# A change to a kernel

A Trainium2 kernel in Tile. Each change is traced through the code before it is run; then its result is given, and at the end why.

## The inputs

From the reference program:

~~~python
D_MODEL = 4096
BATCH = 1
SEQ = 256
DEPTH = 1
MIX_WIDTH = D_MODEL
ML_HEADS = 8
ML_DV = MIX_WIDTH // 2 // ML_HEADS
ML_DQK = ML_DV // 2
ML_WIDTH = ML_HEADS * ML_DV
ML_QK_WIDTH = ML_HEADS * ML_DQK
ML_CHUNK = 64
ML_CONV = 4
NSA_HEADS = 16
NSA_HD = (MIX_WIDTH - ML_WIDTH) // NSA_HEADS
NSA_GROUPS = 4
NSA_HPG = NSA_HEADS // NSA_GROUPS
NSA_WIDTH = NSA_HEADS * NSA_HD
NSA_KV_WIDTH = NSA_GROUPS * NSA_HD
CMP_STRIDE = 16
CMP_LEN = 2 * CMP_STRIDE
CMP_HIDDEN = 2 * NSA_HD
SEL_LEN = 64
SEL_TOPK = 16
SEL_QBLOCK = 64
WIN = 512
WIN_QBLOCK = 128
N_BRANCH = 3
REL_BUCKETS = 32
REL_MAX_DIST = 128
PLE_DIM = 256
EPS = 1e-6
NEG_INF = -1e30
FORCE_SCORE = 1e4
IN_SPLITS = (ML_QK_WIDTH, ML_QK_WIDTH, ML_WIDTH, ML_WIDTH, ML_WIDTH, ML_HEADS, ML_HEADS,
             NSA_WIDTH, NSA_KV_WIDTH, NSA_KV_WIDTH, NSA_KV_WIDTH, NSA_KV_WIDTH,
             NSA_KV_WIDTH, NSA_KV_WIDTH, NSA_HEADS * N_BRANCH, NSA_WIDTH)
IN_WIDTH = sum(IN_SPLITS)
_drawn_inputs = setup_inputs
def setup_inputs(seed: int = 0) -> dict:
    key = jax.random.key(seed)
    ks = jax.random.split(key, 20)
    L = DEPTH
    def nrm(k, shape, s):
        return s * jax.random.normal(k, shape, jnp.float32)
    return {
        'x': nrm(ks[0], (BATCH, SEQ, D_MODEL), 1.0),
        'p': nrm(ks[1], (DEPTH, BATCH, SEQ, PLE_DIM), 1.0),
        'norm_w': 1.0 + nrm(ks[2], (L, D_MODEL), 0.05),
        'w_in': nrm(ks[3], (L, D_MODEL, IN_WIDTH), D_MODEL ** -0.5),
        'ml_conv_w': nrm(ks[4], (L, ML_CONV, 2 * ML_QK_WIDTH), ML_CONV ** -0.5),
        'ml_i_bias': nrm(ks[5], (L, ML_HEADS), 0.1),
        'ml_f_bias': 3.0 + nrm(ks[6], (L, ML_HEADS), 0.5),
        'ml_head_norm_w': 1.0 + nrm(ks[7], (L, ML_HEADS, ML_DV), 0.05),
        'nsa_q_norm_w': 1.0 + nrm(ks[8], (L, NSA_HD), 0.05),
        'nsa_k_norm_w': 1.0 + nrm(ks[9], (L, N_BRANCH, NSA_HD), 0.05),
        'cmp_pe_k': nrm(ks[10], (L, CMP_LEN, NSA_HD), 0.1),
        'cmp_pe_v': nrm(ks[11], (L, CMP_LEN, NSA_HD), 0.1),
        'cmp_k_w1': nrm(ks[12], (L, CMP_LEN * NSA_HD, CMP_HIDDEN), (CMP_LEN * NSA_HD) ** -0.5),
        'cmp_k_w2': nrm(ks[13], (L, CMP_HIDDEN, NSA_HD), CMP_HIDDEN ** -0.5),
        'cmp_v_w1': nrm(ks[14], (L, CMP_LEN * NSA_HD, CMP_HIDDEN), (CMP_LEN * NSA_HD) ** -0.5),
        'cmp_v_w2': nrm(ks[15], (L, CMP_HIDDEN, NSA_HD), CMP_HIDDEN ** -0.5),
        'rel_bias': nrm(ks[16], (REL_BUCKETS, NSA_HEADS), 0.5),
        'w_out': nrm(ks[17], (L, MIX_WIDTH, D_MODEL), MIX_WIDTH ** -0.5),
        'ple_proj': nrm(ks[18], (L, PLE_DIM, D_MODEL), PLE_DIM ** -0.5),
        'ple_gate': nrm(ks[19], (L, D_MODEL, D_MODEL), D_MODEL ** -0.5),
    }
def setup_inputs(seed=0):
    import zlib
    import numpy as np
    out = dict(_drawn_inputs(seed))
    spreads = {}
    factors = {'ml_i_bias': 64.0,
     'ml_head_norm_w': 5.669,
     'nsa_q_norm_w': 8.0,
     'nsa_k_norm_w': 8.0,
     'cmp_pe_k': 8.0,
     'cmp_pe_v': 5.381,
     'rel_bias': 6.063}
    for name, (base, spread) in spreads.items():
        noise = np.random.default_rng([zlib.crc32(name.encode()), seed]).standard_normal(out[name].shape)
        drawn = base * np.exp(spread * noise) if base else spread * noise
        out[name] = __import__('jax').numpy.asarray(drawn.astype(out[name].dtype))
    for name, factor in factors.items():
        out[name] = (out[name] * factor).astype(out[name].dtype)
    return out
~~~

## The kernel

This version passes the check below.

~~~python
from collections import deque
from contextlib import ExitStack
import numpy as np
import concourse.bass as bass
import concourse.tile as tile
from concourse import mybir
from concourse._compat import with_exitstack
from concourse.masks import make_identity
F32 = mybir.dt.float32
F32R = mybir.dt.float32r
AF = mybir.ActivationFunctionType
OP = mybir.AluOpType
AX = mybir.AxisListType
S = 256
D = 4096
EPS = 1e-6
NEG = -1e30
NCMP = 15
HD = 128
COLS = {"kc": 10256, "vc": 10768, "ks": 11280, "vs": 11792, "kw": 12304, "vw": 12816}
COLS.update({f"nz{i}": 13376 + 512 * i for i in range(4)})
COLS.update({f"nq{i}": 8208 + 512 * i for i in range(4)})
COLS.update({f"mq{i}": 512 * i for i in range(2)})
COLS.update({f"mk{i}": 1024 + 512 * i for i in range(2)})
COLS.update({f"mv{i}": 2048 + 512 * i for i in range(4)})
COLS.update({f"mo{i}": 4096 + 512 * i for i in range(4)})
COLS.update({f"mz{i}": 6144 + 512 * i for i in range(4)})
ORDER = ["kc", "vc", "small", "ks", "kw", "vs", "vw",
         "nz0", "nq0", "nz1", "mz0", "nq1", "nz2", "mz1", "nq2", "nz3", "mz2", "nq3", "mz3",
         "mq0", "mk0", "mv0", "mv1", "mq1", "mk1", "mv2", "mv3", "mo0", "mo1", "mo2", "mo3"]
WIDE = [n for n in ORDER if n != "small"]
LOOK = 2
XN = (16, 19, 22, 25)
RAWB = 5
@with_exitstack
def hymba_block(ctx: ExitStack, tc: tile.TileContext, a, out: bass.AP):
    nc = tc.nc
    MM = nc.tensor.matmul
    cp = ctx.enter_context(tc.tile_pool(name="consts", bufs=1))
    wk = ctx.enter_context(tc.tile_pool(name="work", bufs=1))
    psp = ctx.enter_context(tc.tile_pool(name="psum", bufs=1, space=bass.MemoryType.PSUM))
    drp = ctx.enter_context(tc.tile_pool(name="dram", bufs=1, space=bass.MemoryType.DRAM))
    ctx.enter_context(tc.manual_schedule())
    def side(i, shape):
        return psp.tile(shape, F32, tag=f"sd{i}", name=f"sd{i}")
    def utile(shape):
        return wk.tile(shape, F32, tag="u", name="u", bufs=3)
    def sqtile(shape):
        return wk.tile(shape, F32, tag="sq", name="sq")
    def stile(shape):
        return wk.tile(shape, F32, tag="s", name="s", bufs=3)
    def pttile(shape):
        return wk.tile(shape, F32, tag="pt", name="pt", bufs=2)
    def small(shape, tag, bufs=2):
        return wk.tile(shape, F32, tag=tag, name=tag, bufs=bufs)
    def const(name, shape):
        t = cp.tile(shape, F32, name=name + "_c")
        nc.gpsimd.dma_start(t, a[name])
        return t
    nw = cp.tile([128, 32], F32, name="nw")
    nc.scalar.dma_start(nw, a["nw"])
    warm = utile([128, 512])
    nc.vector.memset(warm, 0.0)
    nc.scalar.activation(warm[:, 0:1], warm[:, 1:2], AF.Copy)
    wps = side(3, [128, 512])
    for _ in range(3):
        MM(wps, warm[:, 128:256], warm, start=True, stop=True)
    idn = cp.tile([128, 128], F32, name="idn")
    make_identity(nc, idn)
    epst = cp.tile([128, 1], F32, name="epst")
    nc.gpsimd.memset(epst, EPS)
    ones = cp.tile([8, 128], F32, name="ones")
    nc.gpsimd.memset(ones, 1.0)
    rel33 = cp.tile([33, 16], F32, name="rel33")
    nc.gpsimd.memset(rel33, NEG)
    nc.gpsimd.dma_start(rel33[0:32, :], a["rel"])
    qnw = const("qnw", [128, 1])
    knw = const("knw", [128, 3])
    pe = const("pe", [128, 2, 32])
    gb = const("gbias", [8, 2])
    mask01 = const("mask01", [128, 2, NCMP])
    future = const("future", [128, 128])
    fold = const("fold", [128, 64])
    cwt = const("convw", [128, 16, 4])
    hnw = const("hnw", [128, 16])
    w2 = const("w2", [128, 4, 128])
    rt = cp.tile([128, 2], F32, name="rt")
    cw = cp.tile([128, 3], F32, name="cw")
    biasc = cp.tile([128, 23, 16], F32, name="biasc")
    nc.gpsimd.memset(biasc[:, 15:23], NEG)
    gi = cp.tile([128, 2, 64], F32, name="gi")
    sg = cp.tile([128, 2, 48], F32, name="sg")
    kct = cp.tile([128, 4, NCMP], F32, name="kct")
    vcmp = cp.tile([128, 4, 128], F32, name="vcmp")
    mrow = cp.tile([8, 256], F32, name="mrow")
    gt = cp.tile([128, 3, 8], F32, name="gt")
    em = cp.tile([128, 2, 8], F32, name="em")
    hss = cp.tile([128, 2, 8], F32, name="hss")
    rr = cp.tile([128, 2, 8], F32, name="rr")
    rext_d = drp.tile([16, 128, 384], F32, name="rext_d")
    fifo, urgent = deque(), deque()
    done = set()
    def step():
        for queue in (urgent, fifo):
            while queue:
                try:
                    next(queue[0])
                    return True
                except StopIteration:
                    queue.popleft()
        return False
    def require(flag):
        n = 0
        while flag not in done:
            n += 1
            assert step() and n < 10000, flag
    def rsqrt(dst, src, n):
        nc.scalar.activation(dst, src, AF.Sqrt, scale=1.0 / n, bias=epst[0:dst.shape[0]])
        nc.vector.reciprocal(dst, dst)
    def scaled(dst, ps, t, eng):
        if eng:
            nc.scalar.activation(dst, ps, AF.Copy, scale=rt[:, t:t + 1])
        else:
            nc.vector.tensor_scalar(dst, ps, rt[:, t:t + 1], None, op0=OP.mult)
    nat = [None] * 4
    def t_rms():
        ssq = small([128, 2, 4], "ssq")
        for j in range(4):
            while f"xn{j}" not in done:
                yield
            for t in range(2):
                nc.scalar.activation(nat[j][:, t], nat[j][:, t], AF.Square, accum_out=ssq[:, t, j:j + 1])
                yield
        ss = small([128, 2], "ss")
        nc.vector.tensor_reduce(ss, ssq, axis=AX.X, op=OP.add)
        yield
        rsqrt(rt, ss, D)
        nc.vector.tensor_scalar(cw, knw, qnw[:, 0:1], HD ** -0.5, op0=OP.mult, op1=OP.mult)
        yield
    def t_tables():
        oh = sqtile([33, 864])
        nc.gpsimd.dma_start(oh, a["onehot"])
        for _ in range(4):
            yield
        p0 = side(0, [16, 384])
        MM(p0, rel33, oh[:, 0:384], start=True, stop=True)
        p1 = side(1, [128, 15, 16])
        for c in range(15):
            i0 = 384 + 128 - 16 * c - 31 + 255
            MM(p1[:, c, :], oh[:, i0:i0 + 128], rel33, start=True, stop=True)
            if c % 5 == 4:
                yield
        rext = stile([16, 384])
        nc.vector.tensor_copy(rext, p0)
        nc.gpsimd.dma_start(rext_d, rext[:, None, :].to_broadcast([16, 128, 384]))
        nc.vector.tensor_copy(biasc[:, 0:15], p1)
        yield
    def evac_u(ps, flag):
        u = utile([128, 2, 512])
        scaled(u[:, 0], ps[0], 0, True)
        scaled(u[:, 1], ps[1], 1, False)
        done.add(flag)
        return u
    def transposed(u, t):
        p = side(t, [128, 4, 128])
        for i in range(4):
            nc.tensor.transpose(p[:, i, :], u[:, t, i * 128:(i + 1) * 128], idn)
        return p
    held = {}
    def t_c(ps, flag, kv):
        u = evac_u(ps, flag)
        yield
        ct = wk.tile([128, 4, 256], F32, tag="qt", name="ct", bufs=2)
        held[f"c{kv}"] = ct
        pp = [transposed(u, 0), transposed(u, 1)]
        yield
        nc.scalar.activation(ct[:, :, 0:128], pp[0], AF.Copy)
        nc.vector.tensor_copy(ct[:, :, 128:256], pp[1])
        yield
    xq = [None] * 4
    def t_xp():
        for q in range(4):
            raw = utile([128, 8, 120])
            for kv in range(2):
                o = 16 * (q // 2)
                v = held[f"c{kv}"][:, :, o:o + 240].rearrange("p g (b l) -> p g b l", l=16)
                l0 = 8 * (q % 2)
                for g in range(4):
                    nc.vector.tensor_tensor(
                        raw[:, :, kv * 60 + g * 15:kv * 60 + (g + 1) * 15].rearrange("p l b -> p b l"),
                        v[:, g, :, l0:l0 + 8],
                        pe[:, kv, None, 8 * q:8 * q + 8].to_broadcast([128, 15, 8]), op=OP.add)
                yield
            xq[q] = wk.tile([128, 2, 8, 120], F32R, tag=f"nat{q}", name=f"xq{q}")
            nc.scalar.activation(xq[q][:, 0], raw, AF.Copy)
            nc.vector.tensor_sub(xq[q][:, 1], raw, xq[q][:, 0])
            done.add(f"xq{q}")
            yield
    def t_small(ps, flag):
        st = stile([128, 256])
        nc.vector.tensor_copy(st, ps[0][:, 0:256])
        done.add(flag)
        yield
        p = side(0, [128, 2, 64])
        for t in range(2):
            MM(p[:, t, :], st[:, t * 128:(t + 1) * 128], fold, start=True, stop=True)
        yield
        for t in range(2):
            scaled(gi[:, t], p[:, t], t, t == 0)
        yield
        nc.scalar.activation(sg, gi[:, :, 16:64], AF.Sigmoid)
        yield
        p = side(0, [8, 2, 256])
        for t in range(2):
            for k in range(2):
                nc.tensor.transpose(p[:, k, t * 128:(t + 1) * 128], gi[:, t, 8 * k:8 * k + 8], idn)
        yield
        rows = sqtile([8, 4, 256])
        li, xf, na, ft = (rows[:, k] for k in range(4))
        nc.scalar.activation(li, p[:, 0], AF.Identity, bias=gb[:, 0:1])
        nc.scalar.activation(xf, p[:, 1], AF.Identity, bias=gb[:, 1:2])
        nc.vector.scalar_tensor_tensor(na, xf, -1.0, xf, op0=OP.mult, op1=OP.min)
        nc.vector.tensor_scalar_min(xf, xf, 0.0)
        yield
        nc.scalar.activation(na, na, AF.Exp)
        nc.scalar.activation(na, na, AF.Ln, bias=1.0)
        yield
        nc.vector.tensor_sub(xf, xf, na)
        for t in range(2):
            c = slice(t * 128, (t + 1) * 128)
            nc.vector.tensor_tensor_scan(ft[:, c], ones, xf[:, c], 0.0, OP.mult, OP.add)
        yield
        nc.vector.tensor_sub(li, li, ft)
        nc.vector.tensor_tensor_scan(mrow[:, 0:128], li[:, 0:128], li[:, 0:128], 0.0, OP.max, OP.max)
        c0 = small([8, 1], "c0", 1)
        nc.vector.tensor_add(c0, ft[:, 127:128], mrow[:, 127:128])
        nc.vector.tensor_tensor_scan(mrow[:, 128:256], li[:, 128:256], li[:, 128:256], c0, OP.max, OP.max)
        yield
        gx = na[:, 0:128]
        nc.vector.tensor_scalar(gx, li[:, 0:128], ft[:, 127:128], None, op0=OP.add)
        nc.vector.tensor_add(ft, ft, mrow)
        yield
        p = side(1, [128, 5, 8])
        for i, src in enumerate((li[:, 0:128], gx, li[:, 128:256], ft[:, 0:128], ft[:, 128:256])):
            nc.tensor.transpose(p[:, i, :], src, idn[0:8, 0:8])
        yield
        nc.vector.tensor_copy(gt, p[:, 0:3, :])
        nc.scalar.activation(em, p[:, 3:5, :], AF.Exp, scale=-1.0)
        yield
    def normed(u):
        sq = sqtile([128, 8, 128])
        v = u.rearrange("p t (h d) -> p (t h) d", d=128)
        nc.scalar.activation(sq, v, AF.Square)
        yield
        ss = small([128, 8], "ss8")
        nc.vector.tensor_reduce(ss, sq, axis=AX.X, op=OP.add)
        yield
        nc.scalar.activation(ss, ss, AF.Sqrt, scale=1.0 / HD, bias=epst)
        yield
        nc.vector.reciprocal(ss, ss)
        nc.vector.tensor_tensor(v, v, ss[:, :, None].to_broadcast([128, 8, 128]), op=OP.mult)
        yield
    def t_k(ps, flag, br):
        u = evac_u(ps, flag)
        yield
        if br == 0:
            held["kT"] = wk.tile([128, 4, 2, 256], F32, tag="a", name="kT")
        kt = held["kT"]
        yield from normed(u)
        pp = [transposed(u, 0), transposed(u, 1)]
        yield
        nc.scalar.activation(kt[:, :, br, 0:128], pp[0], AF.Copy, scale=cw[:, br + 1:br + 2])
        nc.vector.tensor_scalar(kt[:, :, br, 128:256], pp[1], cw[:, br + 1:br + 2], None, op0=OP.mult)
        yield
    def t_v(ps, flag, br):
        if br == 0:
            held["v"] = wk.tile([128, 2, 2, 512], F32, tag="b", name="vsw")
        for t in range(2):
            scaled(held["v"][:, t, br], ps[t], t, t == 0)
        done.add(flag)
        yield
    def t_cmp(ps):
        hs = pttile([120, 512])
        nc.scalar.activation(hs, ps, AF.Silu)
        hp = sqtile([128, 2, 4, 128])
        nc.gpsimd.memset(hp, 0.0)
        yield
        p = side(0, [128, 4, 120])
        for c in range(4):
            nc.tensor.transpose(p[:, c, :], hs[:, c * 128:(c + 1) * 128], idn[0:120, 0:120])
        yield
        hk = stile([128, 2, 60])
        nc.vector.tensor_copy(hk, p[:, 0:2, 0:60])
        for h in range(4):
            for c in range(2):
                nc.vector.tensor_copy(hp[:, c, :, 32 * h:32 * h + NCMP],
                                      p[:, 2 + c, 60:120].rearrange("p (g b) -> p g b", b=NCMP))
            if h % 2:
                yield
        pk = side(1, [60, 128])
        pv = side(2, [128, 4, 128])
        for c in range(2):
            MM(pk, hk[:, c, :], w2[:, c, :], start=(c == 0), stop=(c == 1))
        for g in range(4):
            for c in range(2):
                MM(pv[:, g, :], hp[:, c, g, :], w2[:, 2 + c, :], start=(c == 0), stop=(c == 1))
        yield
        ss = small([128, 1], "ss1")
        kn = stile([60, 128])
        nc.scalar.activation(kn, pk, AF.Square, accum_out=ss[0:60])
        nc.scalar.activation(vcmp, pv, AF.Copy)
        yield
        rsqrt(ss[0:60], ss[0:60], HD)
        kn = stile([60, 128])
        nc.scalar.activation(kn, pk, AF.Copy, scale=ss[0:60, 0:1])
        yield
        p = side(3, [128, 60])
        nc.tensor.transpose(p, kn, idn[0:60, 0:60])
        yield
        nc.vector.tensor_scalar(kct, p.rearrange("p (g b) -> p g b", b=NCMP), cw[:, 0:1], None, op0=OP.mult)
        yield
    def t_nz(ps, flag, i):
        j = 2 + i // 2
        if i % 2 == 0:
            nat[j] = wk.tile([128, 2, 1024], F32, tag=f"nat{j}", name=f"y{j}")
        c = (i % 2) * 512
        for t in range(2):
            nc.scalar.activation(nat[j][:, t, c:c + 512], ps[t], AF.Silu, scale=rt[:, t:t + 1])
        done.add(flag)
        yield
    def t_nq(ps, flag, g):
        u = evac_u(ps, flag)
        yield
        yield from normed(u)
        pp = [transposed(u, 0), transposed(u, 1)]
        yield
        qt = wk.tile([128, 4, 256], F32, tag="qt", name="qt", bufs=2)
        nc.scalar.activation(qt[:, :, 0:128], pp[0], AF.Copy)
        nc.vector.tensor_copy(qt[:, :, 128:256], pp[1])
        tb = {}
        def load_tb(h):
            tb[h] = wk.tile([128, 256], F32, tag="tb", name="tb", bufs=3)
            nc.gpsimd.dma_start(tb[h], bass.AP(tensor=rext_d.tensor,
                                               offset=rext_d.offset + (4 * g + h) * 128 * 384 + 127,
                                               ap=[[383, 128], [1, 256]]))
        for h in range(2):
            load_tb(h)
        yield
        pc = side(0, [128, 8, NCMP])
        for t in range(2):
            for h in range(4):
                MM(pc[:, 4 * t + h, :], qt[:, h, t * 128:(t + 1) * 128], kct[:, g, :], start=True, stop=True)
        yield
        sc = small([128, 8, 32], "sc", 1)
        nc.gpsimd.memset(sc, 0.0)
        scv = sc[:, :, 0:NCMP]
        for t in range(2):
            nc.vector.tensor_tensor(scv[:, 4 * t:4 * t + 4], pc[:, 4 * t:4 * t + 4],
                                    biasc[:, 8 - 8 * t:23 - 8 * t, 4 * g:4 * g + 4].rearrange("p c h -> p h c"), op=OP.add)
        m8 = small([128, 8], "mx8")
        nc.vector.tensor_reduce(m8, scv, axis=AX.X, op=OP.max)
        nc.vector.tensor_tensor(scv, scv, m8[:, :, None].to_broadcast([128, 8, NCMP]), op=OP.subtract)
        yield
        nc.scalar.activation(scv, scv, AF.Exp)
        yield
        sm = small([128, 8], "sm8")
        nc.vector.tensor_reduce(sm, scv, axis=AX.X, op=OP.add)
        nc.vector.reciprocal(sm, sm)
        sg4 = sg.rearrange("p t (h b) -> p t h b", b=3)
        nc.vector.tensor_tensor(sm.rearrange("p (t h) -> p t h", t=2), sm.rearrange("p (t h) -> p t h", t=2),
                                sg4[:, :, 4 * g:4 * g + 4, 0], op=OP.mult)
        nc.vector.tensor_tensor(scv, scv, sm[:, :, None].to_broadcast([128, 8, NCMP]), op=OP.mult)
        for t in range(2):
            nc.vector.tensor_tensor(scv[:, 4 * t:4 * t + 4], scv[:, 4 * t:4 * t + 4],
                                    mask01[:, t, None, :].to_broadcast([128, 4, NCMP]), op=OP.mult)
        yield
        pp = side(1, [128, 2, 128])
        for t in range(2):
            nc.tensor.transpose(pp[:, t, :], sc[:, 4 * t:4 * t + 4, :].rearrange("p h c -> p (h c)"), idn)
        yield
        pct = small([128, 2, 128], "pct", 1)
        nc.vector.tensor_copy(pct, pp)
        o = [side(2, [128, 4, 128]), side(3, [128, 4, 128])]
        kt, v = held["kT"], held["v"]
        units = [(h, t) for h in range(4) for t in range(2)]
        sb, mx, sums, ptb, psd = {}, {}, {}, {}, {}
        def scores(i):
            h, t = units[i]
            n = 128 * (t + 1)
            psd[i] = side(0, [128, 2, n])
            MM(psd[i], qt[:, h, t * 128:(t + 1) * 128], kt[:, g, :, 0:n], start=True, stop=True)
            if t == 0 and h + 2 < 4:
                load_tb(h + 2)
        def bias_max(i):
            h, t = units[i]
            n = 128 * (t + 1)
            sb[i] = stile([128, 2, n])
            bias = tb[h] if t else tb[h][:, 128:256]
            nc.vector.tensor_tensor(sb[i], psd[i], bias[:, None, :].to_broadcast([128, 2, n]), op=OP.add)
            mx[i] = small([128, 2], "mx2", 3)
            nc.vector.tensor_reduce(mx[i], sb[i], axis=AX.X, op=OP.max, negate=True)
        def expo(i):
            sums[i] = small([128, 2], "sm2", 3)
            for b in range(2):
                nc.scalar.activation(sb[i][:, b], sb[i][:, b], AF.Exp, bias=mx[i][:, b:b + 1],
                                     accum_out=sums[i][:, b:b + 1])
        def coef(i):
            h, t = units[i]
            nc.vector.reciprocal(sums[i], sums[i])
            nc.vector.tensor_mul(sums[i], sums[i], sg4[:, t, 4 * g + h, 1:3])
        def scale(i):
            for b in range(2):
                nc.scalar.activation(sb[i][:, b], sb[i][:, b], AF.Copy, scale=sums[i][:, b:b + 1])
        def trans(i):
            h, t = units[i]
            psd[i] = side(1, [128, 2, t + 1, 128])
            for b in range(2):
                for s in range(t + 1):
                    nc.tensor.transpose(psd[i][:, b, s, :], sb[i][:, b, s * 128:(s + 1) * 128], idn)
        def copy_pt(i):
            h, t = units[i]
            ptb[i] = pttile([128, 2, t + 1, 128])
            nc.vector.tensor_copy(ptb[i], psd[i])
        def pv(i):
            h, t = units[i]
            MM(o[t][:, h, :], pct[32 * h:32 * h + NCMP, t, :], vcmp[32 * h:32 * h + NCMP, g, :],
               start=True, stop=False)
            for b in range(2):
                for s in range(t + 1):
                    MM(o[t][:, h, :], ptb[i][:, b, s, :], v[:, s, b, g * 128:(g + 1) * 128],
                       start=False, stop=(b == 1 and s == t))
        def at(f, i):
            if 0 <= i < 8:
                f(i)
        for i in range(11):
            at(scores, i)
            at(scale, i - 2)
            at(expo, i - 1)
            at(copy_pt, i - 3)
            yield
            at(coef, i - 1)
            at(bias_max, i)
            at(trans, i - 2)
            at(pv, i - 3)
            yield
        y = nat[2 + g // 2]
        for t in range(2):
            yc = y[:, t, (g % 2) * 512:(g % 2) * 512 + 512]
            nc.vector.tensor_tensor(yc, o[t].rearrange("p h d -> p (h d)"), yc, op=OP.mult)
        yield
    def t_mqk(ps, flag, k, j):
        u = evac_u(ps, flag)
        yield
        pp = [transposed(u, 0), transposed(u, 1)]
        c = utile([128, 4, 259])
        nc.gpsimd.memset(c[:, :, 0:3], 0.0)
        yield
        nc.scalar.activation(c[:, :, 3:131], pp[0], AF.Copy)
        nc.vector.tensor_copy(c[:, :, 131:259], pp[1])
        yield
        acc = sqtile([128, 4, 256])
        for h in range(4):
            w = cwt[:, 8 * k + 4 * j + h]
            nc.vector.tensor_scalar(acc[:, h], c[:, h, 0:256], w[:, 0:1], None, op0=OP.mult)
            for i in range(1, 4):
                nc.vector.scalar_tensor_tensor(acc[:, h], c[:, h, i:i + 256], w[:, i:i + 1], acc[:, h],
                                               op0=OP.mult, op1=OP.add)
            yield
        r = wk.tile([128, 4, 256], F32, tag="qt", name="mqk", bufs=2)
        nc.scalar.activation(r, acc, AF.Silu)
        held[f"m{k}"] = r
        yield
    def t_mv(ps, flag, j):
        if j % 2 == 0:
            held["mv"] = wk.tile([128, 2, 4, 257], F32, tag="b", name="mv")
            nc.gpsimd.memset(held["mv"][:, :, :, 256:257], 1.0)
        for t in range(2):
            scaled(held["mv"][:, t, 2 * (j % 2):2 * (j % 2) + 2, 0:256],
                   ps[t].rearrange("p (h d) -> p h d", d=256), t, t == 0)
        done.add(flag)
        yield
    def t_mlstm(j):
        q, k, v = held["m0"], held["m1"], held["mv"]
        for hl in range(4):
            h = 4 * j + hl
            mb = side(0, [128, 2, 128])
            MM(mb.rearrange("p a b -> p (a b)"), idn[0:8, h:h + 1].to_broadcast([8, 128]), mrow, start=True, stop=True)
            ps = side(1, [128, 3, 128])
            MM(ps[:, 0:2, :].rearrange("p a b -> p (a b)"), k[:, hl, 0:128], q[:, hl, :], start=True, stop=True)
            MM(ps[:, 2, :], k[:, hl, 128:256], q[:, hl, 128:256], start=True, stop=True)
            yield
            w = stile([128, 3, 128])
            tm = stile([128, 2, 128])
            nc.vector.tensor_tensor(tm, mb, future[:, None, :].to_broadcast([128, 2, 128]), op=OP.add)
            nc.scalar.activation(w[:, 1], mb[:, 1], AF.Exp, bias=gt[:, 1, h:h + 1], scale=-1.0)
            yield
            nc.scalar.activation(w[:, 0], tm[:, 0], AF.Exp, bias=gt[:, 0, h:h + 1], scale=-1.0)
            nc.scalar.activation(w[:, 2], tm[:, 1], AF.Exp, bias=gt[:, 2, h:h + 1], scale=-1.0)
            yield
            sc = pttile([128, 3, 128])
            nc.vector.scalar_tensor_tensor(sc, ps, 128 ** -0.5, w, op0=OP.mult, op1=OP.mult)
            yield
            n = [side(2, [128, 257]), side(3, [128, 257])]
            MM(n[0], sc[:, 0], v[:, 0, hl, :], start=True, stop=True)
            MM(n[1], sc[:, 1], v[:, 0, hl, :], start=True, stop=False)
            MM(n[1], sc[:, 2], v[:, 1, hl, :], start=False, stop=True)
            yield
            y = nat[h // 4]
            dn = small([128, 2], "dn")
            for t in range(2):
                den = n[t][:, 256:257]
                d = dn[:, t:t + 1]
                nc.vector.tensor_tensor(d, den, em[:, t, h:h + 1], op=OP.max)
                nc.vector.scalar_tensor_tensor(d, den, -1.0, d, op0=OP.mult, op1=OP.max)
            nc.vector.reciprocal(dn, dn)
            for t in range(2):
                yc = y[:, t, (h % 4) * 256:(h % 4) * 256 + 256]
                nc.vector.scalar_tensor_tensor(yc, n[t][:, 0:256], dn[:, t:t + 1], yc, op0=OP.mult, op1=OP.mult)
            yield
            jk = stile([128, 2, 256])
            for t in range(2):
                nc.scalar.activation(jk[:, t], n[t][:, 0:256], AF.Square, scale=dn[:, t:t + 1],
                                     accum_out=hss[:, t, h:h + 1])
            yield
        hs = slice(4 * j, 4 * j + 4)
        rsqrt(rr[:, :, hs], hss[:, :, hs], 256)
        yield
    def t_mz(ps, flag, j):
        if j % 2 == 0:
            nat[j // 2] = wk.tile([128, 2, 1024], F32, tag=f"nat{j // 2}", name=f"y{j // 2}")
        c = (j % 2) * 512
        for t in range(2):
            nc.scalar.activation(nat[j // 2][:, t, c:c + 512], ps[t], AF.Silu, scale=rt[:, t:t + 1])
        done.add(flag)
        yield
    def t_mo(ps, flag, j):
        u = utile([128, 2, 512])
        for t in range(2):
            nc.scalar.activation(u[:, t], ps[t], AF.Sigmoid, scale=rt[:, t:t + 1])
        done.add(flag)
        yield
        for t in range(2):
            for h in (2 * j, 2 * j + 1):
                yc = nat[h // 4][:, t, (h % 4) * 256:(h % 4) * 256 + 256]
                nc.vector.scalar_tensor_tensor(yc, yc, rr[:, t, h:h + 1], u[:, t, (h % 2) * 256:(h % 2) * 256 + 256],
                                               op0=OP.mult, op1=OP.mult)
        yield
    sh, sl = [None] * 8, [None] * 8
    def new_stat(c):
        sh[c] = wk.tile([128, 4, 256], F32R, tag=f"sh{c}", name=f"sh{c}")
        sl[c] = wk.tile([128, 4, 256], F32R, tag=f"sl{c}", name=f"sl{c}")
    def t_stat(chunks, weighted):
        def trans(c, col0, gate, flag):
            src, o = nat[col0 // 1024], col0 % 1024
            pp = [side(2 * (c % 2) + half, [128, 2, 256]) for half in range(2)]
            for i in range(4):
                for t in range(2):
                    k = o + i * 128
                    nc.tensor.transpose(pp[i // 2][:, i % 2, t * 128:(t + 1) * 128], src[:, t, k:k + 128], idn)
            return pp
        def split(pp, c, col0, gate, flag):
            new_stat(c)
            for half in range(2):
                p = pp[half]
                if col0 // 128 in weighted:
                    for i in range(2):
                        k = 2 * half + i
                        wc = hnw[:, col0 // 128 + k:col0 // 128 + k + 1]
                        nc.scalar.activation(sh[c][:, k], p[:, i], AF.Copy, scale=wc)
                        nc.vector.scalar_tensor_tensor(sl[c][:, k], p[:, i], wc, sh[c][:, k],
                                                       op0=OP.mult, op1=OP.subtract)
                else:
                    hs = slice(2 * half, 2 * half + 2)
                    nc.scalar.activation(sh[c][:, hs], p, AF.Copy)
                    nc.vector.tensor_sub(sl[c][:, hs], p, sh[c][:, hs])
            done.add(flag)
        last = None
        for ch in chunks:
            while ch[2] not in done:
                yield
            pp = trans(*ch)
            if last:
                split(*last)
            last = (pp, *ch)
            yield
        split(*last)
        yield
    units = []
    def gemm_unit(src, mm, pre=None, post=None, narrow=False):
        units.append(dict(src=src, mm=mm, pre=pre, post=post, narrow=narrow))
    ngroup = [0]
    evq = []
    def wide_group(name, w, stat_flag, post, marks=None, after=None):
        flag = f"ev_{name}"
        box = {}
        prev = evq[-2] if len(evq) >= 2 else None
        evq.append(flag)
        def start():
            if prev:
                require(prev)
            box["ps"] = [psp.tile([128, 512], F32, tag=f"mm{t}", name=f"mm{t}", bufs=2) for t in range(2)]
        for u in range(16):
            def mm_end(hi, lo):
                for t in range(2):
                    for j in range(2):
                        for n, (s, m) in enumerate(((sh, hi), (sl, hi), (sh, lo))):
                            MM(box["ps"][t], s[7][:, 2 + j, t * 128:(t + 1) * 128], m[:, j, :], start=False,
                               stop=(j == 1 and n == 2))
            def mm(hi, lo, u=u):
                if u == 15 and name == "g7":
                    return mm_end(hi, lo)
                for j in range(2):
                    c, k = divmod(2 * u + j, 4)
                    first, last = (u == 0 and j == 0), (u == 15 and j == 1)
                    for s, m, st in ((sh, hi, first), (sl, hi, False)):
                        for t in range(2):
                            MM(box["ps"][t], s[c][:, k, t * 128:(t + 1) * 128], m[:, j, :], start=st, stop=False)
                    for t in range(2):
                        MM(box["ps"][t], sh[c][:, k, t * 128:(t + 1) * 128], lo[:, j, :], start=False, stop=last)
            def pre(u=u):
                if u == 0:
                    start()
                if stat_flag and u % 2 == 0:
                    require(f"{stat_flag}{u // 2}")
            def fin(u=u):
                if marks and u % 2:
                    done.add(f"{marks}{u // 2}")
                if u == 15:
                    post(box["ps"], flag)
            gemm_unit(w[u], mm, pre, fin)
            if after:
                after(u)
    def add(*gens):
        fifo.extend(gens)
    xraw = {}
    def split_x(k):
        c, kk = divmod(k, 4)
        if kk == 0:
            new_stat(c)
        x = xraw[c][:, kk]
        nc.scalar.activation(sh[c][:, kk], x, AF.Copy, scale=nw[:, k:k + 1])
        nc.vector.scalar_tensor_tensor(sl[c][:, kk], x, nw[:, k:k + 1], sh[c][:, kk],
                                       op0=OP.mult, op1=OP.subtract)
    def p1_post(name):
        kind, i = name[:2], name[2:]
        i = int(i) if i.isdigit() else 0
        def post(ps, flag):
            if name == "kc":
                add(t_c(ps, flag, 0))
            elif name == "vc":
                add(t_c(ps, flag, 1), t_xp())
            elif name in ("ks", "kw"):
                add(t_k(ps, flag, int(name == "kw")))
                if name == "kw":
                    add(t_tables())
            elif name in ("vs", "vw"):
                add(t_v(ps, flag, int(name == "vw")))
            elif kind == "nz":
                urgent.append(t_nz(ps, flag, i))
            elif kind == "nq":
                add(t_nq(ps, flag, i))
            elif kind in ("mq", "mk"):
                add(t_mqk(ps, flag, int(kind == "mk"), i))
            elif kind == "mv":
                add(t_mv(ps, flag, i))
                if i % 2:
                    add(t_mlstm(i // 2))
            elif kind == "mz":
                urgent.append(t_mz(ps, flag, i))
            elif kind == "mo":
                add(t_mo(ps, flag, i))
                ch = [(c, (c * 512 + 2048) % 4096, f"p1_{c}", f"y{c}") for c in range(8)]
                if i == 2:
                    add(t_stat(ch[:7], range(16)))
                if i == 3:
                    add(t_stat(ch[7:], range(16)))
        return post
    def small_group():
        flag = "ev_small"
        box = {}
        prev = evq[-2]
        evq.append(flag)
        def pre():
            require(prev)
            box["ps"] = [psp.tile([128, 512], F32, tag=f"mm{t}", name=f"mm{t}", bufs=2) for t in range(2)]
        for u in range(4):
            def mm(hi, lo, u=u):
                for j in range(8):
                    c, k = divmod(8 * u + j, 4)
                    MM(box["ps"][0][:, 0:256], hi[:, j], sh[c][:, k], start=(u == 0 and j == 0), stop=False)
                    MM(box["ps"][0][:, 0:256], hi[:, j], sl[c][:, k], start=False, stop=(u == 3 and j == 7))
            gemm_unit(a["w_small"][u], mm, pre if u == 0 else None,
                      (lambda: add(t_small(box["ps"], flag))) if u == 3 else None, narrow=True)
    cbox = {}
    def cmp_unit(u):
        def pre():
            if u == 0:
                cbox["ps"] = side(3, [120, 512])
            if u % 4 == 0:
                require(f"xq{u // 4}")
        def mm(hi, lo):
            o = cbox["ps"]
            for j in range(2):
                l = 2 * u + j
                x = xq[l // 8]
                MM(o, x[:, 0, l % 8, :], hi[:, j, :], start=(l == 0), stop=False)
                MM(o, x[:, 1, l % 8, :], hi[:, j, :], start=False, stop=False)
                MM(o, x[:, 0, l % 8, :], lo[:, j, :], start=False, stop=(l == 31))
        gemm_unit(a["w1"][u], mm, pre, (lambda: add(t_cmp(cbox["ps"]))) if u == 15 else None)
    for name in ORDER:
        if name == "small":
            small_group()
        else:
            wide_group(name, a["w_in"][WIDE.index(name)], None, p1_post(name),
                       marks="p1_" if name == ORDER[-1] else None,
                       after=cmp_unit if name == "vw" else None)
    start2 = len(units)
    def load_x(n):
        held[f"x{n}"] = utile([128, 2, 512])
        nc.gpsimd.dma_start(held[f"x{n}"], a["x"][:, n * 512:(n + 1) * 512].rearrange("(t p) c -> p t c", p=128))
    def t_x1(ps, flag, n):
        if n % 2 == 0:
            nat[n // 2] = wk.tile([128, 2, 1024], F32, tag=f"nat{n // 2}", name=f"x1_{n // 2}")
        for t in range(2):
            nc.vector.tensor_add(nat[n // 2][:, t, (n % 2) * 512:(n % 2) * 512 + 512], ps[t], held[f"x{n}"][:, t])
        done.add(flag)
        if n + 2 < 8:
            load_x(n + 2)
        yield
    def p2_post(n):
        def post(ps, flag):
            add(t_x1(ps, flag, n))
            ch = [(c, c * 512, f"p2_{c}", f"r{c}") for c in range(8)]
            if n == 6:
                add(t_stat(ch[:7], ()))
            if n == 7:
                add(t_stat(ch[7:], ()))
        return post
    for n in range(8):
        wide_group(f"o{n}", a["w_out"][n], "y" if n == 0 else None, p2_post(n), marks="p2_" if n == 7 else None)
    pbox = {}
    def proj_unit(n):
        def mm(hi, lo):
            ps = [side(2 * (n % 2) + t, [128, 512]) for t in range(2)]
            ph, pl = held["ph"], held["pl"]
            for t in range(2):
                tk = slice(t * 128, (t + 1) * 128)
                for j in range(2):
                    MM(ps[t], ph[:, j, tk], hi[:, j, :], start=(j == 0), stop=False)
                    MM(ps[t], pl[:, j, tk], hi[:, j, :], start=False, stop=False)
                    MM(ps[t], ph[:, j, tk], lo[:, j, :], start=False, stop=(j == 1))
            pbox[n] = ps
        gemm_unit(a["ple_proj"][n], mm, (lambda: require("r7")) if n == 0 else None)
    def t_p():
        pr = pttile([128, 2, 256])
        nc.gpsimd.dma_start(pr, a["p"])
        yield
        ph = wk.tile([128, 2, 256], F32R, tag="a", name="ph")
        pl = wk.tile([128, 2, 256], F32R, tag="b", name="pl")
        nc.scalar.activation(ph, pr, AF.Copy)
        nc.vector.tensor_sub(pl, pr, ph)
        held["ph"], held["pl"] = ph, pl
        yield
    def t_out(ps, flag, n):
        u = utile([128, 2, 512])
        if n == 7:
            for t in range(2):
                for c in (slice(0, 256), slice(256, 512)):
                    nc.scalar.activation(u[:, t, c], ps[t][:, c], AF.Sigmoid)
                    nc.vector.tensor_tensor(u[:, t, c], u[:, t, c], pbox[n][t][:, c], op=OP.mult)
                    nc.vector.tensor_add(u[:, t, c], u[:, t, c], nat[3][:, t, 512 + c.start:512 + c.stop])
                nc.sync.dma_start(out[t * 128:(t + 1) * 128, n * 512:(n + 1) * 512], u[:, t])
            done.add(flag)
            return
        for t in range(2):
            nc.scalar.activation(u[:, t], ps[t], AF.Sigmoid)
        done.add(flag)
        yield
        for t in range(2):
            nc.vector.tensor_tensor(u[:, t], u[:, t], pbox[n][t], op=OP.mult)
            nc.vector.tensor_add(u[:, t], u[:, t], nat[n // 2][:, t, (n % 2) * 512:(n % 2) * 512 + 512])
            nc.gpsimd.dma_start(out[t * 128:(t + 1) * 128, n * 512:(n + 1) * 512], u[:, t])
            yield
    for n in range(8):
        wide_group(f"g{n}", a["ple_gate"][n], "r" if n == 0 else None,
                   lambda ps, flag, n=n: add(t_out(ps, flag, n)), after=lambda u, n=n: proj_unit(n) if u == 7 else None)
    raws, splits = {}, {}
    def load(n):
        if n < 16:
            c, k = n // 2, 2 * (n % 2)
            if k == 0:
                xraw[c] = utile([128, 4, 256])
            nc.sync.dma_start(xraw[c][:, k:k + 2], a["xt"][c, :, k:k + 2])
        raws[n] = wk.tile([128, 8, 64] if units[n]["narrow"] else [128, 2, 512], F32, tag="raw", name="raw", bufs=RAWB)
        if n == 0:
            for j in range(2):
                nc.sync.dma_start(raws[n][:, j], units[n]["src"][:, j])
        else:
            nc.sync.dma_start(raws[n], units[n]["src"])
        if n in XN:
            j = XN.index(n)
            nat[j] = wk.tile([128, 2, 1024], F32, tag=f"nat{j}", name=f"xn{j}")
            nc.sync.dma_start(nat[j], a["x"][:, j * 1024:(j + 1) * 1024].rearrange("(t p) c -> p t c", p=128))
    def split(n):
        r = raws.pop(n)
        if n == 0:
            hi = wk.tile([128, 2, 512], F32R, tag="whi", name="whi", bufs=LOOK + 1)
            lo = wk.tile([128, 2, 512], F32R, tag="wlo", name="wlo", bufs=LOOK + 1)
            for j in range(2):
                split_x(j)
                nc.scalar.activation(hi[:, j], r[:, j], AF.Copy)
                nc.vector.tensor_sub(lo[:, j], r[:, j], hi[:, j])
            splits[n] = (hi, lo)
            return
        if n < 16:
            split_x(2 * n)
            split_x(2 * n + 1)
        if n - 1 in XN:
            done.add(f"xn{XN.index(n - 1)}")
        if units[n]["narrow"]:
            hl = wk.tile([128, 8, 128], F32R, tag="whi", name="whl", bufs=LOOK + 1)
            nc.scalar.activation(hl[:, :, 0:64], r, AF.Copy)
            nc.vector.tensor_sub(hl[:, :, 64:128], r, hl[:, :, 0:64])
            splits[n] = (hl, None)
            return
        hi = wk.tile([128, 2, 512], F32R, tag="whi", name="whi", bufs=LOOK + 1)
        lo = wk.tile([128, 2, 512], F32R, tag="wlo", name="wlo", bufs=LOOK + 1)
        nc.scalar.activation(hi, r, AF.Copy)
        nc.vector.tensor_sub(lo, r, hi)
        splits[n] = (hi, lo)
    N = len(units)
    nload = 0
    while nload < RAWB:
        load(nload)
        nload += 1
    add(t_rms())
    for n in range(LOOK):
        split(n)
        load(nload)
        nload += 1
    for n in range(N):
        if n + LOOK < N:
            split(n + LOOK)
        if nload < N:
            load(nload)
            nload += 1
        if n == start2 + 4:
            add(t_p())
            load_x(0)
            load_x(1)
        un = units[n]
        if un["pre"]:
            un["pre"]()
        un["mm"](*splits.pop(n))
        if un["post"]:
            un["post"]()
        if n >= 3:
            step()
    while step():
        pass
def _bucket(dist):
    n = np.maximum(dist, 0)
    nf = np.maximum(n, 1).astype(np.float32)
    large = 16 + (np.log(nf / np.float32(16)) / np.float32(np.log(8.0)) * np.float32(16)).astype(np.int32)
    return np.where(n < 16, n, np.minimum(large, 31))
def _onehot():
    d = np.concatenate([255 - np.arange(384), np.arange(480) - 255])
    o = np.zeros((33, d.size), np.float32)
    o[np.where(d < 0, 32, _bucket(d)), np.arange(d.size)] = 1.0
    return o
def _blocks(w, cols, roll=0):
    k = w.shape[0]
    o = np.empty((len(cols), k // 256, 128, 2, 512), w.dtype)
    for g, c in enumerate(cols):
        b = w[:, c:c + 512]
        if roll:
            b = np.concatenate([b[roll:], b[:roll]])
        o[g] = b.reshape(k // 256, 2, 128, 512).transpose(0, 2, 1, 3)
    return o
def _layout(i):
    x = i["x"][0]
    w_in = i["w_in"][0]
    wide = [512 * n for n in range(8)]
    c = np.ascontiguousarray
    t = np.arange(256)[:, None]
    valid = (t >= 16 * np.arange(NCMP)[None] + 31).astype(np.float32)
    ar = {
        "x": c(x),
        "xt": c(x.T.reshape(8, 4, 128, 256).transpose(0, 2, 1, 3)),
        "w_in": _blocks(w_in, [COLS[n] for n in WIDE]),
        "w_out": _blocks(i["w_out"][0], wide, 2048),
        "ple_gate": _blocks(i["ple_gate"][0], wide),
        "ple_proj": _blocks(i["ple_proj"][0], wide)[:, 0],
        "p": c(i["p"][0, 0].T.reshape(2, 128, 256).transpose(1, 0, 2)),
        "w_small": c(np.concatenate([w_in[:, 8192:8208], w_in[:, 13328:13376]], 1)
                     .reshape(4, 8, 128, 64).transpose(0, 2, 1, 3)),
        "w1": c(np.concatenate([i["cmp_k_w1"][0], i["cmp_v_w1"][0]], 1)
                .reshape(16, 2, 128, 512).transpose(0, 2, 1, 3)),
        "w2": c(np.concatenate([i["cmp_k_w2"][0], i["cmp_v_w2"][0]], 0).reshape(4, 128, 128).transpose(1, 0, 2)),
        "nw": c(i["norm_w"][0].reshape(32, 128).T),
        "rel": c(i["rel_bias"]),
        "onehot": _onehot(),
        "qnw": c(i["nsa_q_norm_w"][0].reshape(128, 1)),
        "knw": c(i["nsa_k_norm_w"][0].T),
        "pe": c(np.stack([i["cmp_pe_k"][0].T, i["cmp_pe_v"][0].T], 1)),
        "gbias": c(np.stack([i["ml_i_bias"][0], i["ml_f_bias"][0]], 1)),
        "mask01": c(valid.reshape(2, 128, NCMP).transpose(1, 0, 2)),
        "future": np.where(np.arange(128)[:, None] > np.arange(128)[None], np.float32(-NEG), np.float32(0)),
        "fold": np.concatenate([np.eye(64, dtype=np.float32)] * 2),
        "convw": c(i["ml_conv_w"][0].reshape(4, 16, 128).transpose(2, 1, 0)),
        "hnw": c(i["ml_head_norm_w"][0].reshape(16, 128).T),
    }
    return ar
def kernel(**inputs):
    import concourse.bacc as _bacc
    from concourse.bass_utils import run_bass_kernel_spmd as _run
    arrays = _layout({n: np.asarray(v) for n, v in inputs.items()})
    nc = _bacc.Bacc("TRN2", target_bir_lowering=False, num_devices=1)
    args = {n: nc.dram_tensor(f"in_{n}", v.shape, mybir.dt.from_np(v.dtype), kind="ExternalInput").ap()
            for n, v in arrays.items()}
    out = nc.dram_tensor("out_x", (S, D), F32, kind="ExternalOutput").ap()
    with tile.TileContext(nc) as tc:
        hymba_block(tc, args, out)
    r = _run(nc, [{f"in_{n}": v for n, v in arrays.items()}], core_ids=[0])
    return r.results[0]["out_x"].reshape(1, S, D)
~~~

## The check

Each version is built for the chip and then run in the instruction-level simulator with its race detector on. The run must end, and the outputs must be finite and agree with the reference within bounds. A version can fail by a data race, a semaphore race, a deadlock, NaN or inf, wrong values, a read of memory that it has not written, or a refusal by the build. The simulator fills memory that was never written with NaN and refuses most reads of bytes that still belong to an earlier tile. Tile gives a tile its slot at its first write; tiles of one tag take their slots in the order in which the code first writes them, while other ready work may be reordered; a deadlock over slots is found when the kernel is built.

## Change 1, to the kernel above

~~~diff
--- before.py
+++ after.py
@@ -97,6 +97,7 @@
     em = cp.tile([128, 2, 8], F32, name="em")
     hss = cp.tile([128, 2, 8], F32, name="hss")
     rr = cp.tile([128, 2, 8], F32, name="rr")
+    mrow_d = drp.tile([8, 256], F32, name="mrow_d")
     rext_d = drp.tile([16, 128, 384], F32, name="rext_d")
     fifo, urgent = deque(), deque()
     done = set()
@@ -180,22 +181,18 @@
     xq = [None] * 4
     def t_xp():
         for q in range(4):
-            raw = utile([128, 8, 120])
+            xq[q] = wk.tile([128, 8, 120], F32, tag=f"nat{q}", name=f"xq{q}")
             for kv in range(2):
                 o = 16 * (q // 2)
                 v = held[f"c{kv}"][:, :, o:o + 240].rearrange("p g (b l) -> p g b l", l=16)
                 l0 = 8 * (q % 2)
                 for g in range(4):
                     nc.vector.tensor_tensor(
-                        raw[:, :, kv * 60 + g * 15:kv * 60 + (g + 1) * 15].rearrange("p l b -> p b l"),
+                        xq[q][:, :, kv * 60 + g * 15:kv * 60 + (g + 1) * 15].rearrange("p l b -> p b l"),
                         v[:, g, :, l0:l0 + 8],
                         pe[:, kv, None, 8 * q:8 * q + 8].to_broadcast([128, 15, 8]), op=OP.add)
                 yield
-            xq[q] = wk.tile([128, 2, 8, 120], F32R, tag=f"nat{q}", name=f"xq{q}")
-            nc.scalar.activation(xq[q][:, 0], raw, AF.Copy)
-            nc.vector.tensor_sub(xq[q][:, 1], raw, xq[q][:, 0])
             done.add(f"xq{q}")
-            yield
     def t_small(ps, flag):
         st = stile([128, 256])
         nc.vector.tensor_copy(st, ps[0][:, 0:256])
@@ -239,6 +236,7 @@
         gx = na[:, 0:128]
         nc.vector.tensor_scalar(gx, li[:, 0:128], ft[:, 127:128], None, op0=OP.add)
         nc.vector.tensor_add(ft, ft, mrow)
+        nc.gpsimd.dma_start(mrow_d, mrow)
         yield
         p = side(1, [128, 5, 8])
         for i, src in enumerate((li[:, 0:128], gx, li[:, 128:256], ft[:, 0:128], ft[:, 128:256])):
@@ -280,21 +278,24 @@
         done.add(flag)
         yield
     def t_cmp(ps):
-        hs = pttile([120, 512])
-        nc.scalar.activation(hs, ps, AF.Silu)
+        hs = pttile([128, 256])
+        for kv in range(2):
+            r = slice(64 * kv, 64 * kv + 60)
+            nc.scalar.activation(hs[r], ps[r], AF.Silu)
         hp = sqtile([128, 2, 4, 128])
         nc.gpsimd.memset(hp, 0.0)
         yield
-        p = side(0, [128, 4, 120])
+        p = side(0, [128, 4, 60])
         for c in range(4):
-            nc.tensor.transpose(p[:, c, :], hs[:, c * 128:(c + 1) * 128], idn[0:120, 0:120])
+            r = slice(64 * (c // 2), 64 * (c // 2) + 60)
+            nc.tensor.transpose(p[:, c, :], hs[r, (c % 2) * 128:(c % 2 + 1) * 128], idn[r, r])
         yield
         hk = stile([128, 2, 60])
-        nc.vector.tensor_copy(hk, p[:, 0:2, 0:60])
+        nc.vector.tensor_copy(hk, p[:, 0:2, :])
         for h in range(4):
             for c in range(2):
                 nc.vector.tensor_copy(hp[:, c, :, 32 * h:32 * h + NCMP],
-                                      p[:, 2 + c, 60:120].rearrange("p (g b) -> p g b", b=NCMP))
+                                      p[:, 2 + c, :].rearrange("p (g b) -> p g b", b=NCMP))
             if h % 2:
                 yield
         pk = side(1, [60, 128])
@@ -481,10 +482,19 @@
         yield
     def t_mlstm(j):
         q, k, v = held["m0"], held["m1"], held["mv"]
+        mbs = {}
+        def load_m(hl):
+            mbs[hl] = wk.tile([128, 2, 128], F32, tag="tb", name="mb", bufs=3)
+            nc.gpsimd.dma_start(mbs[hl], bass.AP(tensor=mrow_d.tensor, offset=mrow_d.offset + (4 * j + hl) * 256,
+                                                 ap=[[0, 128], [1, 256]]))
+        for hl in range(2):
+            load_m(hl)
+        yield
         for hl in range(4):
             h = 4 * j + hl
-            mb = side(0, [128, 2, 128])
-            MM(mb.rearrange("p a b -> p (a b)"), idn[0:8, h:h + 1].to_broadcast([8, 128]), mrow, start=True, stop=True)
+            mb = mbs.pop(hl)
+            if hl + 2 < 4:
+                load_m(hl + 2)
             ps = side(1, [128, 3, 128])
             MM(ps[:, 0:2, :].rearrange("p a b -> p (a b)"), k[:, hl, 0:128], q[:, hl, :], start=True, stop=True)
             MM(ps[:, 2, :], k[:, hl, 128:256], q[:, hl, 128:256], start=True, stop=True)
@@ -586,8 +596,8 @@
         split(*last)
         yield
     units = []
-    def gemm_unit(src, mm, pre=None, post=None, narrow=False):
-        units.append(dict(src=src, mm=mm, pre=pre, post=post, narrow=narrow))
+    def gemm_unit(src, mm, pre=None, post=None, kind="wide"):
+        units.append(dict(src=src, mm=mm, pre=pre, post=post, kind=kind))
     ngroup = [0]
     evq = []
     def wide_group(name, w, stat_flag, post, marks=None, after=None):
@@ -690,23 +700,22 @@
                     MM(box["ps"][0][:, 0:256], hi[:, j], sh[c][:, k], start=(u == 0 and j == 0), stop=False)
                     MM(box["ps"][0][:, 0:256], hi[:, j], sl[c][:, k], start=False, stop=(u == 3 and j == 7))
             gemm_unit(a["w_small"][u], mm, pre if u == 0 else None,
-                      (lambda: add(t_small(box["ps"], flag))) if u == 3 else None, narrow=True)
+                      (lambda: add(t_small(box["ps"], flag))) if u == 3 else None, kind="narrow")
     cbox = {}
     def cmp_unit(u):
         def pre():
             if u == 0:
-                cbox["ps"] = side(3, [120, 512])
+                cbox["ps"] = side(3, [128, 256])
             if u % 4 == 0:
                 require(f"xq{u // 4}")
-        def mm(hi, lo):
+        def mm(raw, _):
             o = cbox["ps"]
             for j in range(2):
                 l = 2 * u + j
-                x = xq[l // 8]
-                MM(o, x[:, 0, l % 8, :], hi[:, j, :], start=(l == 0), stop=False)
-                MM(o, x[:, 1, l % 8, :], hi[:, j, :], start=False, stop=False)
-                MM(o, x[:, 0, l % 8, :], lo[:, j, :], start=False, stop=(l == 31))
-        gemm_unit(a["w1"][u], mm, pre, (lambda: add(t_cmp(cbox["ps"]))) if u == 15 else None)
+                for kv in range(2):
+                    MM(o[64 * kv:64 * kv + 60], xq[l // 8][:, l % 8, 60 * kv:60 * kv + 60],
+                       raw[:, j, 256 * kv:256 * kv + 256], start=(l == 0), stop=(l == 31))
+        gemm_unit(a["w1"][u], mm, pre, (lambda: add(t_cmp(cbox["ps"]))) if u == 15 else None, kind="raw")
     for name in ORDER:
         if name == "small":
             small_group()
@@ -791,7 +800,7 @@
             if k == 0:
                 xraw[c] = utile([128, 4, 256])
             nc.sync.dma_start(xraw[c][:, k:k + 2], a["xt"][c, :, k:k + 2])
-        raws[n] = wk.tile([128, 8, 64] if units[n]["narrow"] else [128, 2, 512], F32, tag="raw", name="raw", bufs=RAWB)
+        raws[n] = wk.tile([128, 8, 64] if units[n]["kind"] == "narrow" else [128, 2, 512], F32, tag="raw", name="raw", bufs=RAWB)
         if n == 0:
             for j in range(2):
                 nc.sync.dma_start(raws[n][:, j], units[n]["src"][:, j])
@@ -817,7 +826,10 @@
             split_x(2 * n + 1)
         if n - 1 in XN:
             done.add(f"xn{XN.index(n - 1)}")
-        if units[n]["narrow"]:
+        if units[n]["kind"] == "raw":
+            splits[n] = (r, None)
+            return
+        if units[n]["kind"] == "narrow":
             hl = wk.tile([128, 8, 128], F32R, tag="whi", name="whl", bufs=LOOK + 1)
             nc.scalar.activation(hl[:, :, 0:64], r, AF.Copy)
             nc.vector.tensor_sub(hl[:, :, 64:128], r, hl[:, :, 0:64])
~~~

### Trace

1. Hunks in order.
- `mrow_d`: new DRAM tile [8, 256].
- `t_xp`: `xq[q]` becomes F32 [128, 8, 120] on tag `nat{q}`, written directly by the adds. The `u` staging tile, the hi/lo split and one `yield` go.
- `t_small`: GpSimd DMA `mrow` to `mrow_d`.
- `t_cmp`: `hs` [128, 256], Silu on partitions 0:60 and 64:124. `p = side(0, [128, 4, 60])` takes four transposes from those two partition ranges.
- `t_mlstm`: `mb` comes by broadcast DMA into tag `tb` (bufs 3), in place of a matmul into `sd0`. One `yield` added.
- `gemm_unit`: `narrow` becomes `kind`.
- `cmp_unit`: `cbox["ps"] = side(3, [128, 256])`, fp32 matmuls into two partition ranges, weights taken from the raw tile.
- `load` and `split`: `kind` tests; raw units skip the split.

2. `xq` contents. For kv 0..1 and g 0..3 the columns `kv * 60 + g * 15` run over 0, 15, 30, 45, 60, 75, 90, 105, each 15 wide, so all 120 columns of all 8 rows are written. `done.add(f"xq{q}")` now follows the second `yield`, after both kv halves are traced. Size is 8×120×4 = 3840 bytes, below the 8192 of tag `nat{q}`. Does the slot come free? The previous tile `xn{q}` is last read by `t_rms`, which is ahead in `fifo`, so it does.

3. `cmp_unit` accumulation. At l = 0, kv 0 writes partitions 0:60 (quadrants 0, 1) and kv 1 writes 64:124 (quadrants 2, 3), both with `start=True`, in the one bank of `sd3` (256 fp32 = 1 KiB). Does the second start clear the first group's bits? The Trainium skill, PSUM — Partial Sum Buffer, says that `first_mm` clears only the quadrants the matmul writes and that groups in different quadrants are independent. The groups share no quadrant. l = 15 accumulates in both, and l = 31 stops both. Both matmuls read operands from partitions 0:128, so they are column tiles of one row range, which may share a bank. Operands: lhsT [128, 60] F32, rhs [128, 256] F32, output starting at partition 0 or 64, a legal tile start. `w1` is concatenated k then v along axis 1, so `256 * kv` picks the matching weights. Values match the old diagonal blocks, now in plain fp32.

4. `raw` slots, bufs 5. At main-loop trip n the order is `split(n + 2)`, `load(n + 7)`, `mm(n)`: the prologue leaves `nload` at 7. Before the change raw m was released at `split(m)`, traced at trip m−2, so after `load(n + 7)` the live tiles were n+3..n+7, five. Now a cmp unit m holds its raw tile until `mm(m)` at trip m. The vw group starts at unit 16+16+4+16+16+16 = 84, and units alternate: 84 wide, 85 cmp, 86 wide, ..., 115 cmp.
- Trip 83: `split(85)` releases nothing; `load(90)` is traced with 85..89 unreleased. The sixth tile needs a release from `mm(85)` or `split(86)`, both traced later.
- Is that a cycle? `load(90)` sits on the sync queue, which issues only loads here. `split(86)` on ScalarE and VectorE needs raw 86 (loaded) and a `whi` slot. Cmp units take no `whi`, so the tiles in order are 82, 83, 84, 86: it needs `mm(82)` done. `mm(82)` needs only `split(82)`. No instruction of these depends on `load(90)`.
- Middle trips: at trip 99, `load(106)` is traced with 99, 101, 102..105 unreleased. `mm(99)` needs raw 99 and `xq`. `split(102)` at trip 100 needs raw 102, already loaded. The first reader of raw 106 is `split(106)` at trip 104, by which point 99, 101, 102 and 103 have their last readers traced ahead of it.
- General trip: at the first use of raw m (trip m−2 for wide, m for cmp) the tiles still held are at most m−1 (or m−2) and m, plus later loads.
The loads stall longer, but every needed release is traced before the consumer of the stalled load, so no cycle forms on in-order queues.

5. `t_cmp` Silu. `hs[0:60]` and `hs[64:124]` are written from exactly the partitions the matmuls wrote. Partitions 60:64 and 124:128 of `ps` and `hs` are never read. `idn[r, r]` with r = 64:124 is an identity block at the same partitions as `hs[r]`.

6. `t_cmp` transposes. The loop gives:
- c = 0: `hs[0:60, 0:128]` to `p[:, 0, :]`, bytes 0..240.
- c = 1: `hs[0:60, 128:256]` to bytes 240..480.
- c = 2: `hs[64:124, 0:128]` to bytes 480..720.
- c = 3: `hs[64:124, 128:256]` to bytes 720..960.
All four outputs cover partitions 0:128 of one tile of 960 bytes, one bank (`sd0`). The row position of a matmul is the start partition of its SBUF operands, so c = 0, 1 run on the row tile at 0 and c = 2, 3 on the row tile at 64, each with 60 rows. Before the change all four read `hs[0:120]` from partition 0, one row tile. Does anything order c = 1 against c = 2? They are adjacent on TensorE with no `yield` between them, they write disjoint columns, and they have no data dependency on each other. Tile gives these two TensorE instructions queue order only, and that is not enough across row tiles of one tiling mode writing one bank and quadrant. The same skill page on PSUM states that different row tiles may not access one bank at the same time, that software must synchronise them, and that two such writes raise the collision error.
One count needs resolving: `pv(i)` in the passing code also uses row starts `32 * h` into `o[t]`. There, each such matmul is followed by an accumulation into the same bytes `o[t][:, h, :]` by a full 128-row matmul, and is preceded by full-array matmuls or transposes. Two partial row tiles are never adjacent on disjoint columns there, though that alone does not show them ordered. The new c = 1, c = 2 pair is exactly that case: rows 0:60 and rows 64:124 occupy disjoint array rows and can run together. A possible incidental wait: c = 2 needs the second Silu. That is a wait on ScalarE, not on completion of c = 1, so it orders nothing between the two writes. The bank conflict stands.

7. `mrow_d` and `mb`. The store follows both scans that write `mrow[:, 0:128]` and `mrow[:, 128:256]`. `load_m` reads offset `(4 * j + hl) * 256`, from 0 to 1792, with 256 elements, ending at 2048, inside the tile. A zero step on the DRAM source is a broadcast, which the Trainium skill, DMA: Bandwidth & Descriptors, allows. The AP carries `mrow_d.tensor`, in the form `load_tb` uses for `rext_d`; `t_small` is traced long before `t_mlstm`. Shapes [128, 2, 128] against [128, 256] agree in element count. Tag `tb`: hl 0 and 1 are loaded, at hl = 0 the third slot takes 2, at hl = 1 tile 3 takes the slot of tile 0, whose readers `tm` and `w[:, 1]` are already traced. 1024 bytes equals the old `tb` size. `tm` now has two SBUF inputs, both starting at partition 0.

8. Weighing. Space does not grow, slots close in steps 2, 4 and 7, and the accumulation closes in step 3. The remaining fault is step 6: two TensorE writes from different row tiles into bank `sd0` with queue order only, present in the instruction stream on every schedule. Less likely are a builder check that refuses this pair at build time, or a slot deadlock on `raw`. The forecast is a PSUM bank conflict reported as a race in `t_cmp`.

Verdict before the run: it fails with a data race (chance of passing: 22 in 100).

### Result

The version failed with a data race.

~~~text
PsumBankConflict: PSUM bank conflict (core 0): PE WRITE(sd0_2404) and the earlier PE WRITE(sd0_2404) both use PSUM bank 5, partitions 0-31, and nothing orders them: the earlier instruction is PE instruction #1356 and engine PE is only synchronized with PE instructions through #1342. PSUM collision: two Tensor Engine matmuls from different row tiles (stationary operands at SBUF partitions 0 and 64, tiling mode 64x128) write the same PSUM bank quadrant (partitions 0-127 and 0-127) without ordering. The PE array runs different row tiles of one tiling mode concurrently; on trn2 this is NRT error 1004 (PSUM_COLLISION) at 4 or more fp32 columns per matmul and silently wrong sums at 1-2 columns.
Prior Instruction I-2406 :  PE Matmult out=[dt.float32@sd0_2404_set+60:[[240, 128], [1, 60]]] in=[dt.float32@idn_77_set:[[128, 60], [1, 60]], dt.float32@pt_2379_set+128:[[256, 60], [1, 128]]] start_tensor_calc=True stop_tensor_calc=True is_transpose=True tile_size=(64, 128) tile_position=(0, 0) 
Current Instruction I-2407 :  PE Matmult wait:S[Activation_49]>=168 out=[dt.float32@sd0_2404_set+120:[[240, 128], [1, 60]]] in=[dt.float32@idn_77_set+8256:[[128, 60], [1, 60]], dt.float32@pt_2379_set+16384:[[256, 60], [1, 128]]] start_tensor_calc=True stop_tensor_calc=True is_transpose=True tile_size=(64, 128) tile_position=(64, 0) 
~~~

## Why change 1 failed

Another version passed the same check. Against the failing version:

~~~diff
--- before.py
+++ after.py
@@ -285,17 +285,18 @@
         hp = sqtile([128, 2, 4, 128])
         nc.gpsimd.memset(hp, 0.0)
         yield
-        p = side(0, [128, 4, 60])
-        for c in range(4):
-            r = slice(64 * (c // 2), 64 * (c // 2) + 60)
-            nc.tensor.transpose(p[:, c, :], hs[r, (c % 2) * 128:(c % 2 + 1) * 128], idn[r, r])
+        pp = [side(0, [128, 2, 60]), side(2, [128, 2, 60])]
+        for kv in range(2):
+            r = slice(64 * kv, 64 * kv + 60)
+            for c in range(2):
+                nc.tensor.transpose(pp[kv][:, c, :], hs[r, c * 128:(c + 1) * 128], idn[r, r])
         yield
         hk = stile([128, 2, 60])
-        nc.vector.tensor_copy(hk, p[:, 0:2, :])
+        nc.vector.tensor_copy(hk, pp[0])
         for h in range(4):
             for c in range(2):
                 nc.vector.tensor_copy(hp[:, c, :, 32 * h:32 * h + NCMP],
-                                      p[:, 2 + c, :].rearrange("p (g b) -> p g b", b=NCMP))
+                                      pp[1][:, c, :].rearrange("p (g b) -> p g b", b=NCMP))
             if h % 2:
                 yield
         pk = side(1, [60, 128])
~~~

The fault is in `t_cmp`. All four transposes write `p = side(0, [128, 4, 60])`, 4×60×4 = 960 bytes per partition, one bank. I-2406 is c = 1: output `+60`, input `pt_2379_set+128`, `tile_position=(0, 0)`. I-2407 is c = 2: output `+120`, input offset 16384 = 64×256, so partition 64, `tile_position=(64, 0)`. Both cover output partitions 0-127. The only wait printed on I-2407 is on `Activation_49`, likely the second Silu, so nothing holds it until I-2406 ends.

The rule comes from the Trainium skill, PSUM — Partial Sum Buffer: different row tiles must not access one bank at once, and software has to synchronise them. The message agrees. Before the change every transpose read `hs` from partition 0 with `idn[0:120, 0:120]`, one row position, so queue order sufficed.

The repair, `pp = [side(0, [128, 2, 60]), side(2, [128, 2, 60])]`, gives each row tile its own tag and bank, and the two copy statements read `pp[0]` and `pp[1]`. That cures this pair. A later `pv = side(2, ...)` takes the slot after those copies.

A chip would be harmed where the two overlap: that page reports error 1004 at four or more fp32 columns per matmul, and these write 60. Not run on a chip.

The trace in hindsight. Step 6 decided it: the c = 1, c = 2 pair, the row tiles at 0 and 64, the shared bank and the ScalarE-only wait match the message.

Step 4 holds, and so does one bound in it. "the tiles still held are at most m−1 (or m−2) and m": at trip 84, before `split(86)`, cmp tile 85 is held with 86; at trip 86, `split(88)` finds 87 and 88, both m−1 and m as stated, beside later loads; for a cmp unit at trip 87, `mm(87)` holds 87 and later loads such as 89, while 85 had its last reader traced at trip 85. The bound and its conclusion stay true.

The build raised no refusal and no `raw` deadlock. The account of `pv(i)` in step 6 was inferred.

To carry over. When a change feeds matmuls or transposes from different SBUF start partitions, list the row position and PSUM bank of each pair of TensorE writes, neighbouring or not, that no wait orders. Two partial row tiles of one tiling mode writing one bank and quadrant need separate PSUM tiles, or a completion wait or an explicit drain between them, even on disjoint columns.
